# A change to a kernel

A Trainium2 kernel in raw Bass. Each change is traced through the code before it is run; then its result is given, and at the end why.

## The inputs

From the reference program:

~~~python
D_MODEL = 1024
BATCH = 1
SEQ = 256
DEPTH = 2
DEC_BATCH = 8
DEC_SEQ = 8
PAST_LEN = 2048
PAGE_SIZE = 128
MIX_WIDTH = D_MODEL
GLA_HEADS = 4
GLA_WIDTH = MIX_WIDTH // 2
GLA_DV = GLA_WIDTH // GLA_HEADS
GLA_DK = GLA_DV // 2
GLA_KW = GLA_HEADS * GLA_DK
GLA_RANK = 16
GLA_GATE_NORM = 16.0
GDN_HEADS = 4
GDN_WIDTH = MIX_WIDTH - GLA_WIDTH
GDN_DK = GDN_WIDTH // GDN_HEADS
GDN_DV = GDN_DK
CONV_W = 4
CHUNK = 64
PEER_HEADS = 8
PEER_QDIM = 256
PEER_HALF = PEER_QDIM // 2
N_KEYS = 128
N_EXPERTS = N_KEYS * N_KEYS
PEER_TOPK = 16
PEER_BLOCK = 256
PLE_DIM = 256
EPS = 1e-6
SPLIT_SIZES = (GLA_KW, GLA_KW, GLA_WIDTH, GLA_WIDTH, GLA_RANK, 3 * GDN_WIDTH, GDN_WIDTH, GDN_HEADS, GDN_HEADS)
IN_WIDTH = sum(SPLIT_SIZES)
kernel_name = 'hybrid_gla_gdn_peer_step'
~~~

## The kernel

This version passes the check below. Parts that the changes do not touch are left out, as marked.

~~~python
from contextlib import ExitStack
import concourse.bass as bass
from concourse import mybir
F32 = mybir.dt.float32
U32 = mybir.dt.uint32
ALU = mybir.AluOpType
ACT = mybir.ActivationFunctionType
AX = mybir.AxisListType.X
P = 128
EPS = 1e-6
GATE_NORM = 16.0
LOWEST = -3.0e38
TILES = 3
# ... lines 14 to 16 left out
TOPK = 16
G = 8
WCOLS = 256
RING = 5
BANK = 512
def hybrid_trunk(nc, x_prompt, x_sample, state_gla, state_gdn, state_conv, p_prompt, p_sample,
# ... lines 23 to 26 left out
    DEPTH, NB, HG, DK, DV = state_gla.shape
    HD = state_gdn.shape[2]
    SEQ, D = x_prompt.shape[1:]
# ... lines 30 to 32 left out
    KD = D // P
    NEXP = peer_u.shape[1]
    HP, NK = peer_sub_keys.shape[1], peer_sub_keys.shape[3]
# ... lines 36 to 49 left out
    STEPS = [HP, HP, HP // 2]
    NSTEP = sum(STEPS)
# ... lines 52 to 60 left out
    with ctx:
# ... lines 62 to 64 left out
        xn = sb("xn", [P, TILES, D])
        aT = sb("aT", [P, KD, TILES * P])
        wring = sb("wring", [P, RING, KD, WCOLS])
        par_rows = sb("par_rows", [P, P])
        par = sb("par", [P, 76])
        PAR_MIX, PAR_FFN, PAR_PLE, PAR_CONV, PAR_GLA, PAR_GDN, PAR_BG = 0, 8, 16, 24, 72, 73, 74
        gain_row = sb("gain_row", [P, D])
        bias_row = gain_row[0:1, :]
# ... lines 73 to 75 left out
        ones = sb("ones", [P, P])
# ... lines 77 to 88 left out
        ssq = sb("ssq", [P, 4])
        rstd = sb("rstd", [P, 4])
# ... lines 91 to 120 left out
        def view(off, *dims, rows=P):
            n = 1
            for d in dims:
                n *= d
            assert off + n <= ARENA, (off, dims)
            v = arena[0:rows, off:off + n]
            if len(dims) == 2:
                v = v.rearrange("p (a b) -> p a b", b=dims[1])
            elif len(dims) == 3:
                v = v.rearrange("p (a b c) -> p a b c", b=dims[1], c=dims[2])
            return v
# ... lines 132 to 169 left out
        def temp(i, which, rows=P):
# ... lines 171 to 185 left out
        SUM_BANK = [(6, 7, 6), (7, 7, 6)]
        OUT_UNITS = [(0, m) for m in range(4)] + [(i, m) for m in range(4) for i in (1, 2)]
        LAST_UNIT = [3, 10, 11]
        MIX_BANK = (3, 7, 6)
# ... lines 190 to 195 stand in the diff
        keys_n = view(0, 2 * HP, P)
        qT = view(26112, 2, TILES * P)
        scores = view(16384, NSTEP, 2, NK)
        keysT = view(21504, 2 * HP, NK)
        diag = view(23552, G, P)
        onehot = view(24576, 2, TOPK, TOPK)
        cand = view(25088, TOPK, TOPK)
        cand2 = view(25344, TOPK * TOPK)
# ... lines 204 to 209 stand in the diff
        HEADS = [1, 2, 3, 4, 5, 6, 7, 0]
        POS = {hd: n for n, hd in enumerate(HEADS)}
        pe_beside, act_beside, dve_beside = {}, {}, {}
        for n_, hd_ in enumerate(HEADS[2:]):
            a_ = 4 * n_
# ... lines 215 to 220 left out
        for i_ in range(2):
            b_ = PER_TILE * (i_ + 1)
            dve_beside[b_] = [("add", i_)]
            act_beside[b_ + 1] = [("square", i_)]
            dve_beside[b_ + 2] = [("mean", i_)]
            act_beside[b_ + 2] = [("root", i_)]
            dve_beside[b_ + 3] = [("scale", i_)]
            pe_beside[b_ + 3, 1] = [("turn", i_)]
            act_beside[b_ + 5] = [("turn", i_)]
            for m_, at_ in enumerate((6, 7, 10, 11)):
                pe_beside[b_ + at_, 0] = [("embed", i_, m_, 0)]
# ... lines 232 to 237 stand in the diff
            return ps[:, 4 + m if i == 2 else 6 + m % 2, 0:WCOLS]
        def emb_of(i, m):
            if i == 2:
                return ps[:, 2 + m // 2, WCOLS * (m % 2):WCOLS * (m % 2 + 1)]
            return ps[:, 6 + m % 2, WCOLS:2 * WCOLS]
# ... lines 243 to 246 left out
        def heads(n, rows=P, cols=P):
            return ps[0:rows, n, 0:NH * P].rearrange("p (a b) -> p a b", b=P)[:, :, 0:cols]
        def sem(name):
            return ctx.enter_context(nc.semaphore(name))
# ... lines 251 to 256 stand in the diff
            layer_sems.append(sem(name))
            return layer_sems[-1]
# ... lines 259 to 264 left out
        rows_loaded = lsem("rows_loaded")
# ... lines 266 to 270 left out
        par_ready = lsem("par_ready")
        pT_ready = lsem("pT_ready")
        hist_ready = lsem("hist_ready")
        sq_done = lsem("sq_done")
        var_ready = lsem("var_ready")
        std_ready = lsem("std_ready")
# ... lines 277 to 282 stand in the diff
        soft_ready = lsem("soft_ready")
        g_ready = lsem("g_ready")
# ... lines 285 to 308 left out
        tail_ready = lsem("tail_ready")
        conv_rows_ready = lsem("conv_rows_ready")
# ... lines 311 to 317 stand in the diff
        v2_T = lsem("v2_T")
        v2tok_ready = lsem("v2tok_ready")
# ... lines 320 to 367 left out
        idx_ready = lsem("idx_ready")
        x_ready = lsem("x_ready")
        u_loaded = [lsem(f"u_loaded{r}") for r in range(G)]
        v_loaded = [lsem(f"v_loaded{r}") for r in range(G)]
        u_free = lsem("u_free")
# ... lines 373 to 377 left out
        ple_mm = lsem("ple_mm")
        ple_sig = lsem("ple_sig")
        ple_done = lsem("ple_done")
        act_step = lsem("act_step")
        dve_step = lsem("dve_step")
# ... lines 383 to 388 left out
            def after(self, ins):
                self.n += 1
                ins.then_inc(self.own, 1)
            def settle(self):
                self.eng.wait_ge(self.own, self.n)
# ... lines 394 to 407 left out
        def _(sp):
            sp.dma_start(h[:, 0:2, :], xp).then_inc(x_loaded, 16)
            sp.dma_start(h[0:64, 2, :], xs).then_inc(x_loaded, 16)
            sp.dma_start(h[64:P, 2, :], xs).then_inc(x_loaded, 16)
            with sp.Fori(0, DEPTH) as layer:
# ... lines 413 to 423 left out
                sp.dma_start(ptok[:, 0:2, :], pp).then_inc(ptok_loaded, 16)
                sp.dma_start(ptok[0:64, 2, :], pz).then_inc(ptok_loaded, 16)
                sp.dma_start(ptok[64:P, 2, :], pz).then_inc(ptok_loaded, 16)
# ... lines 427 to 433 left out
                sp.dma_start(w_up[:, :], of(w_gla_up, layer)).then_inc(small_loaded, 16)
# ... lines 435 to 440 left out
                def load_block(n):
                    t, c = blocks[n]
                    if n >= B_PQ + RING:
                        sp.wait_ge(q_mm, 1 + 2 * (n - RING - B_PQ))
                    elif n >= RING:
                        sp.wait_ge(block_used, n - RING + 1)
                    sp.dma_start(wring[:, n % RING, :, :],
                                 t[bass.ds(layer, 1), :, c:c + WCOLS].rearrange(
# ... lines 449 to 451 left out
                sp.dma_start(gain_row[:, :], row(norm_ffn, layer).to_broadcast([P, D])
                             ).then_inc(rows_loaded, 16)
# ... lines 454 to 478 stand in the diff
            for t, value in ((ident, 0.0), (twin, 0.0), (ones, 1.0), (zero, 0.0), (incl64, 1.0),
                             (incl128, 1.0), (low128, 1.0), (sub16, 1.0), (incl8, 1.0), (low8, 1.0),
                             (same8, 1.0), (seqmask, 1.0), (half_of, 1.0), (reset, 1.0), (ba, 0.0), (gst, 0.0),
                             (eps, EPS), (table_base, 0.0), (hid, 0.0)):
# ... lines 483 to 513 left out
            with pool.Fori(0, DEPTH) as layer:
                pool.wait_ge(xT_done, 1)
# ... lines 516 to 587 left out
                for q4 in range(NQUAD):
                    step = q4 // 4
                    if q4 % 4 == 0:
                        pool.wait_ge(idx_ready, step + 1)
                    for n in range(Q4 * q4, Q4 * q4 + Q4):
                        at = idx_u[:, step % 3, n % TOPK:n % TOPK + 1]
                        pool.wait_ge(u_free, n + 1)
                        pool.indirect_dma_start(
                            urow[:, n % G, :], None, u_l,
                            bass.IndirectOffsetOnAxis(ap=at, axis=0)).then_inc(u_loaded[n % G], 16)
                    for n in range(Q4 * q4, Q4 * q4 + Q4):
                        at = idx_u[:, step % 3, n % TOPK:n % TOPK + 1]
                        pool.wait_ge(v_free, n + 1)
                        pool.indirect_dma_start(
                            vrow[:, n % G, :], None, v_l,
                            bass.IndirectOffsetOnAxis(ap=at, axis=0)).then_inc(v_loaded[n % G], 16)
                pool.wait_ge(u_free, G + NSTEP * TOPK)
                pool.wait_ge(v_free, G + NSTEP * TOPK)
# ... lines 606 to 621 left out
            return (0, 1, 2) if k < INNER else (0, 1)
        def evacuations(upto, who):
# ... lines 624 to 640 stand in the diff
                R = ROWS[i]
                act.wait_ge(go_mm if which == 0 else do_mm, n + 1)
                if which == 0:
                    act.wait_ge(att_ready, 3)
                act.activation(squares(which, i).rearrange("p (a b) -> p a b", b=R),
                               heads(3 + i, P, R), ACT.Square).then_inc(on_sq, 1)
            def out_log(which, n):
                i = ORDER[which][n]
                act.wait_ge(on_sum, TILES * which + n + 1)
                act.activation(squares(which, i), bank(SUM_BANK[which][n], cols=NH * ROWS[i]), ACT.Ln,
                               bias=eps[:, 0:1], scale=1.0 / P).then_inc(on_ln, 1)
            def out_inverse(which, n):
                act.wait_ge(on_ln, TILES * which + n + 1)
                v = squares(which, ORDER[which][n])
                act.activation(v, v, ACT.Exp, scale=-0.5).then_inc(on_inv, 1)
            def out_norm(which):
                for n in range(TILES):
                    out_square(which, n)
                for n in range(TILES):
                    out_log(which, n)
# ... lines 661 to 669 stand in the diff
                act.activation(pT[:, 1, :], ps[:, 6, 0:TILES * P], ACT.Copy).then_inc(pT_ready, 1)
                def conv_silu(f):
                    act.wait_ge(conv_done, f + 1)
                    act.activation(qkvc[:, f, :], qkvc[:, f, :], ACT.Silu).then_inc(qkv_act, 1)
                for n, (name, f, blk) in enumerate(units):
# ... lines 675 to 703 left out
                    if n == 5:
# ... lines 705 to 718 left out
                        act.activation(q_mid[:, :, :], q_mid[:, :, :], ACT.Ln,
                                       bias=ones[:, 0:1]).then_inc(gx_ready, 1)
                        act.activation(beta[:, :, :], ba[:, :, 0:HD], ACT.Sigmoid
                                       ).then_inc(soft_ready, 1)
                    if n == 14:
                        act.wait_ge(gst_ready, 1)
                        act.activation(eb[:, :, :], gst[:, :, :], ACT.Exp)
                        act.activation(kds[:, :, :], kds[:, :, :], ACT.Exp).then_inc(gst_exp, 1)
# ... lines 727 to 744 left out
                for m in range(5):
                    c = slice(512 * m, 512 * (m + 1))
                    act.activation(l2sq[:, c], qkvc[:, 0:2 * NH, :].rearrange("p a b -> p (a b)")[:, c],
                                   ACT.Square).then_inc(l2_sq, 1)
                for m in range(5):
                    act.wait_ge(l2_sum, m + 1)
                    act.activation(l2sq[:, 512 * m:512 * (m + 1)], bank(m % 3), ACT.Ln,
                                   bias=eps[:, 0:1]).then_inc(l2_ln, 1)
# ... lines 753 to 759 stand in the diff
                    act.activation(v2tok[0:ROWS[i], i, :], bank(i, ROWS[i]), ACT.Copy
                                   ).then_inc(v2tok_ready, 1)
                for i in range(TILES):
                    act.wait_ge(k2_T, i + 1)
                    act.activation(k2tok[0:ROWS[i], i, :], bank(i, ROWS[i]), ACT.Copy
# ... lines 765 to 769 left out
                for i in range(TILES):
                    R = ROWS[i]
                    act.wait_ge(dargs, i + 1)
                    act.activation(temp(i, 0, R)[:, :, 0:R], temp(i, 0, R)[:, :, 0:R], ACT.Exp,
                                   scale=-1.0)
# ... lines 775 to 787 left out
                for k, (to, _, _, who) in enumerate(solve):
                    for i in solve_tiles(k):
                        n += 1
                        if who == "act":
                            R = ROWS[i]
                            act.wait_ge(solve_mm, n)
                            act.activation(slot(to[i], R)[:, :, 0:R], heads(i + 3 * (k % 2), R, R),
                                           ACT.Copy).then_inc(solve_act, 1)
                for i in range(2):
                    act.wait_ge(y_mm, i + 1)
                    act.activation(temp(i, 0), heads(1), ACT.Copy).then_inc(y_out, 1)
                    if i == 0:
# ... lines 800 to 802 left out
                        act.activation(vnew(2, 64), heads(7, 64), ACT.Copy).then_inc(vs_ready, 1)
# ... lines 804 to 806 left out
                    act.activation(vnew(i), heads(2), ACT.Copy).then_inc(vn_ready, 1)
# ... lines 808 to 816 left out
                def softmax(step):
# ... lines 818 to 820 left out
                    act.activation(gexp[:, :], cv[:, :], ACT.Exp, bias=ncv[:, 0:1],
                                   accum_out=esum[:, 0:1]).then_inc(gate_exp, 1)
                def first_scores():
                    act.wait_ge(q_mm, 1)
                    act.activation(qT[:, :, 0:P], bank(4, cols=2 * P).rearrange(
                        "p (c t) -> p c t", c=2), ACT.Copy).then_inc(q_out, 1)
                    act.wait_ge(score_mm, 1)
                    act.activation(scores[:, 0:1, :, :].rearrange("p a b c -> p (a b c)"),
                                   ps[:, 4, 2 * P:2 * P + 2 * NK], ACT.Copy).then_inc(score_out, 1)
                def tile_root(i):
# ... lines 831 to 837 stand in the diff
                    act.wait_ge(xT_done, KD + i + 1)
                    for b in range(2):
                        ins = act.activation(aT[:, 4 * b:4 * b + 4, P * i:P * (i + 1)],
                                             heads(XT_BANK[i][b]), ACT.Copy)
                    ins.then_inc(aT_ready, 1)
                def gather_operand(i):
                    if i > 0:
                        act.wait_ge(u_free, G + TOPK * HP * i)
                    else:
                        act.wait_ge(score_out, 1)
                    act.activation(x_bank, xn[:, i, :], ACT.Copy).then_inc(x_ready, 1)
# ... lines 849 to 863 left out
                def score(hd):
# ... lines 865 to 870 left out
                    act.activation(scores[rows, s0:s0 + 1, :, :].rearrange(flat),
                                   score_of(2)[rows, :], ACT.Copy).then_inc(score_out, 1)
# ... lines 873 to 876 left out
                def square(i):
                    act.wait_ge(h_added, i + 1)
# ... lines 879 to 896 stand in the diff
                    if n >= 2:
                        act.wait_ge(ple_done, n - 1)
                    act.activation(sig[:, n % 2, :], gate_of(i, m), ACT.Sigmoid
                                   ).then_inc(ple_sig, 1)
                for q4 in range(NQUAD):
                    step, first = q4 // 4, Q4 * q4
                    unit = ident if step < 2 * HP else twin
                    c = slice(first % TOPK, first % TOPK + Q4)
                    act.wait_ge(u_free, G + first + Q4)
# ... lines 906 to 910 left out
                    for n in range(first, first + Q4):
                        act.wait_ge(v_free, n + 1)
                        act.activation(diag[:, n % G, :], unit[:, :], ACT.Copy,
                                       scale=wgt[:, step % 3, n % TOPK:n % TOPK + 1]
# ... lines 915 to 917 left out
                    for what, *of_ in act_beside.get(q4, ()):
                        if what == "query":
                            query(*of_)
                        elif what == "score":
                            score(*of_)
                        elif what == "square":
                            square(*of_)
                        elif what == "root":
# ... lines 926 to 961 stand in the diff
                return t[0:R, 0:R].unsqueeze(1).to_broadcast([R, NH, R])
            def per_head(t, R, n=P):
                return t.unsqueeze(2).to_broadcast([R, NH, n])
            def out_norm(which, own):
                gain = par[:, PAR_GLA + which:PAR_GLA + which + 1]
# ... lines 967 to 980 left out
            def pick_first(step, picks):
                s_ = scores[:, step, :, :]
                dve.wait_ge(score_out, 1 if step == 0 else POS[step] + 2 if step < HP else HP + 1)
# ... lines 984 to 1031 left out
            def pick_fourth_rest(step, picks):
# ... lines 1033 to 1044 left out
                if step >= 3:
                    dve.wait_ge(v_free, G + TOPK * (step - 2))
                dve.tensor_scalar(idx_u[:, step % 3, :], idx_f[:, :], table_base[:, 0:1], None,
                                  ALU.add).then_inc(idx_ready, 1)
# ... lines 1049 to 1069 left out
            def dots(q4):
                step = q4 // 4
                if q4 % PER_TILE == 0:
                    dve.wait_ge(x_ready, q4 // PER_TILE + 1)
                for n in range(Q4 * q4, Q4 * q4 + Q4):
                    k = n % TOPK
                    dve.wait_ge(u_loaded[n % G], (n // G + 1) * 16)
                    dve.tensor_tensor_reduce(
                        out=urow[:, n % G, :], in0=urow[:, n % G, :], in1=x_bank, scale=1.0,
                        scalar=0.0, op0=ALU.mult, op1=ALU.add,
                        accum_out=hid[:, step % 3, k:k + 1]).then_inc(u_free, 1)
# ... lines 1081 to 1085 left out
            def add_sum(i):
                dve.wait_ge(v_free, G + TOPK * sum(STEPS[:i + 1]))
                dve.tensor_tensor(h[:, i, :], h[:, i, :],
# ... lines 1089 to 1103 stand in the diff
                dve.wait_ge(ple_sig, n + 1)
# ... lines 1105 to 1115 stand in the diff
                for f in range(NC3):
                    ins = dve.tensor_copy(hv[:, f, :, 0:CONV_W - 1], ps[:, 4, 24 * f:24 * (f + 1)]
# ... lines 1118 to 1121 left out
                own.after(dve.tensor_tensor(ypos[:, :, :], ba[:, :, HD:2 * HD],
                                            ad[:, 1, :].unsqueeze(1).to_broadcast([P, TILES, HD]),
# ... lines 1124 to 1154 left out
                scale = float(DK) ** -0.5
# ... lines 1156 to 1206 left out
                for c in range(SEQ // GLA_CHUNK):
                    dve.wait_ge(gU_mm, c + 1)
                    at = GLA_CHUNK * (c + 1) - 1
                    for r in range(2):
                        for s_ in range(2):
# ... lines 1212 to 1215 left out
                            else:
                                ins = dve.scalar_tensor_tensor(
                                    gS[rows, r, :], gS[rows, r, :], e_all[rows, r, at:at + 1], u,
# ... lines 1219 to 1228 stand in the diff
                dve.sem_inc(qk_ready, 1)
                dve.wait_ge(gs_decayed, 1)
                gs4 = gSs[:, :, :].rearrange("p (b r) v -> p b r v", r=2)
                for n in range(8):
# ... lines 1233 to 1236 left out
                    dve.tensor_tensor(s_, s_, ps[rows, n % 3, :].rearrange("p (b v) -> p b v", b=4),
                                      ALU.add).then_inc(gs_add, 1)
# ... lines 1239 to 1303 left out
                for k, (to, _, _, who) in enumerate(solve):
                    for i in solve_tiles(k):
# ... lines 1306 to 1315 left out
                        if who == "+":
                            dve.tensor_tensor(t, src, t, ALU.add).then_inc(solve_dve, 1)
# ... lines 1318 to 1335 left out
                for n in range(12):
                    for j in (n,) if n < 5 else (5, 6, 7) if n == 5 else ():
# ... lines 1338 to 1340 left out
                        dve.tensor_tensor(s_, s_, bank(j % 3).rearrange("p (b v) -> p b v", b=4),
                                          ALU.add).then_inc(ds_add, 1)
# ... lines 1343 to 1347 left out
                    if n == LAST_UNIT[i]:
                        tile_rstd(i, i + 1, own)
                        if i == 0:
                            dve.wait_ge(rows_loaded, 16)
                        dve.scalar_tensor_tensor(xn[:, i, :], h[:, i, :], rstd[:, i:i + 1],
                                                 gain_row[:, :], ALU.mult, ALU.mult
                                                 ).then_inc(xn_ready, 1)
# ... lines 1355 to 1358 left out
                    if n == 6:
                        dve.sem_inc(u_free, G)
# ... lines 1361 to 1366 left out
                for q4 in range(NQUAD):
# ... lines 1368 to 1372 left out
                    if step < NSTEP:
                        pick_part(step, part, True, picks)
                    for what, i, *of_ in dve_beside.get(q4, ()):
                        if what == "add":
                            add_sum(i)
                        elif what == "mean":
# ... lines 1379 to 1417 stand in the diff
                                       xn[:, i, P * k:P * (k + 1)], ident[:, :])
                ins.then_inc(xT_done, 1)
            def arrived(n):
                pe.wait_ge(w_loaded[n % RING], 16 * (n // RING + 1))
            def product(out, n, c, cols, moving):
                for k in range(KD):
                    ins = mm(out, wring[:, n % RING, k, c:c + cols], moving(k), k == 0, k == KD - 1)
                return ins
            def out_sum(which, n):
                i = ORDER[which][n]
                pe.wait_ge(on_sq, TILES * which + n + 1)
                before = SUM_BANK[which][:n]
                if SUM_BANK[which][n] in before:
                    pe.wait_ge(on_ln, TILES * which + before.index(SUM_BANK[which][n]) + 1)
# ... lines 1432 to 1437 stand in the diff
                transpose_rows()
                pe.wait_ge(ptok_loaded, 48)
# ... lines 1440 to 1522 left out
                def l2_sums(pieces):
                    for m in pieces:
                        pe.wait_ge(l2_sq, m + 1)
                        if m >= 3:
                            pe.wait_ge(l2_ln, m - 2)
# ... lines 1528 to 1561 left out
                pe.wait_ge(l2_ln, 5)
# ... lines 1563 to 1714 left out
                for n in range(12):
# ... lines 1716 to 1746 left out
                        ins.then_inc(key_T, 1)
                    if n == 6:
# ... lines 1749 to 1758 stand in the diff
                        ins.then_inc(q_mm, 1)
                        pe.wait_ge(q_out, 1)
                        for c in range(2):
                            ins = mm(ps[:, 4, P * (2 + c):P * (3 + c)], qT[:, c, 0:P],
                                     keysT[:, c, :])
                        ins.then_inc(score_mm, 1)
# ... lines 1765 to 1773 stand in the diff
                        arrived(blk)
                    if part == 0 and POS[hd] > 0:
                        pe.wait_ge(q_out, 1 + 2 * (POS[hd] - 1) + c + 1)
                    for k in range(4 * part, 4 * part + 4):
                        ins = mm(ps[:, 6 + c, t0:NT], wring[:, blk % RING, k, P * c:P * (c + 1)],
                                 aT[:, k, t0:NT], k == 0, k == KD - 1)
                    if part == 1:
                        ins.then_inc(q_mm, 1)
                def score(hd):
                    pe.wait_ge(q_out, 1 + 2 * POS[hd] + 2)
                    pe.wait_ge(score_out, POS[hd] + 1)
                    for i in range(1 if hd == 0 else 0, TILES):
                        for c in range(2):
                            ins = mm(score_of(i)[:, P * c:P * (c + 1)],
                                     qT[:, c, P * i:P * (i + 1)], keysT[:, 2 * hd + c, :])
                    ins.then_inc(score_mm, 1)
                for hd in HEADS[:2]:
                    for c in range(2):
                        query(hd, c, 0)
# ... lines 1793 to 1824 stand in the diff
                           w_proj[:, k, WCOLS * m:WCOLS * (m + 1)], k == 0, k == KP - 1)
                def add_rows(first):
                    tile = first // (TOPK * HP)
                    for n in (first, first + 1):
                        pe.wait_ge(v_loaded[n % G], (n // G + 1) * 16)
                        pe.wait_ge(diag_ready, n + 1)
                        for m in range(2):
                            ins = mm(bank(ACC_BANK[tile] + m), diag[:, n % G, :],
# ... lines 1833 to 1835 left out
                for q4 in range(NQUAD):
                    if q4 == PER_TILE:
                        pe.wait_ge(score_out, HP + 1)
                    elif q4 == 2 * PER_TILE:
                        pe.wait_ge(h_added, 1)
                    for part in range(2):
                        add_rows(Q4 * q4 + 2 * part)
                        for what, *of_ in pe_beside.get((q4, part), ()):
                            if what == "query":
                                query(*of_)
                            elif what == "score":
                                score(*of_)
                            elif what == "turn":
                                turn(*of_)
                            else:
                                embed(*of_)
                    if q4 == NQUAD - 3:
# ... lines 1853 to 1858 stand in the diff
                    embed(2, m, 1)
                meet(pe, layer)
_INS = ["x_prompt", "x_sample", "state_gla", "state_gdn", "state_conv", "p_prompt", "p_sample",
        "norm_mix", "w_in", "w_gla_up", "b_gla_gate", "gla_norm", "conv_w", "gdn_a_log",
        "gdn_dt_bias", "gdn_norm", "w_out", "norm_ffn", "w_peer_q", "peer_sub_keys", "peer_u",
        "peer_v", "norm_ple", "w_ple_gate", "b_ple_gate", "w_ple_proj", "norm_final"]
# ... lines 1865 to 1892 left out
~~~

## The check

Each version is built for the chip and then run in the instruction-level simulator with its race detector on. The run must end, and the outputs must be finite and agree with the reference within bounds. A version can fail by a data race, a semaphore race, a deadlock, NaN or inf, wrong values, a read of memory that it has not written, or a refusal by the build. The simulator fills memory that was never written with NaN and refuses most reads of bytes that still belong to an earlier tile.

## Change 1, to the kernel above

~~~diff
--- before.py
+++ after.py
@@ -190,6 +190,7 @@
         KEY_BANK = (4, 0, 1, 2)
         XT_BANK = [(2, 4), (0, 1), (2, 3)]
         ACC_BANK = (0, 2, 0)
+        TURN_BANK = (6, 6, 0)
         oall = aT
         urow = view(0, G, D)
         vrow = view(G * D, G, D)
@@ -204,6 +205,7 @@
         s_cut = view(25856, 2, NK)
         w_proj = view(26880, KP, D)
         sig = view(26112, 2, WCOLS)
+        fin_row = view(16384, D)
         Q4 = 4
         NQUAD = NSTEP * TOPK // Q4
         PER_TILE = HP * TOPK // Q4
@@ -232,6 +234,11 @@
                 pe_beside[b_ + at_, 1] = [("embed", i_, m_, 1)]
                 act_beside[b_ + at_ + 2] = [("embed", i_, m_)]
                 dve_beside[b_ + at_ + 3] = [("embed", i_, m_)]
+        n_ = PER_TILE + 16
+        act_beside[n_] = [("next_square", 0)]
+        dve_beside[n_ + 1] = [("next_mean", 0)]
+        act_beside[n_ + 1] = [("next_root", 0)]
+        dve_beside[n_ + 2] = [("next_scale", 0)]
         ps = ctx.enter_context(nc.psum_tensor("ps", [P, 8, BANK], F32))
         x_bank = ps[:, 4:6, :].rearrange("p a b -> p (a b)")
         def gate_of(i, m):
@@ -251,6 +258,7 @@
         x_loaded, const_ready, layer_done, cleared = map(
             sem, ("x_loaded", "const_ready", "layer_done", "cleared"))
         y_stored = sem("y_stored")
+        start_norm = sem("start_norm")
         pool_made, met = map(sem, ("pool_made", "met"))
         layer_sems = []
         def lsem(name):
@@ -277,6 +285,7 @@
         xn_ready = lsem("xn_ready")
         xT_done = lsem("xT_done")
         aT_ready = lsem("aT_ready")
+        aT_half = lsem("aT_half")
         unit_mm = lsem("unit_mm")
         unit_out = lsem("unit_out")
         y_in = lsem("y_in")
@@ -311,7 +320,6 @@
         l2_sq = lsem("l2_sq")
         l2_sum = lsem("l2_sum")
         l2_ln = lsem("l2_ln")
-        l2_inv = lsem("l2_inv")
         qk_ready = lsem("qk_ready")
         k2_T = lsem("k2_T")
         k2tok_ready = lsem("k2tok_ready")
@@ -454,25 +462,28 @@
                 for n in range(RING, B_PQ + 2 * RING):
                     load_block(n)
                 sp.wait_ge(mix_add, 12)
-                sp.wait_ge(xn_ready, 2 * TILES)
+                sp.wait_ge(xn_ready, TILES)
                 sp.dma_start(bias_row, row(b_ple_gate, layer)).then_inc(rows_loaded, 16)
                 sp.dma_start(w_proj[:, :, :], w_ple_proj[bass.ds(layer, 1), :, :].rearrange(
                     "o (k p) n -> p (o k) n", p=P)).then_inc(wproj_loaded, 16)
                 for n in range(B_PQ + 2 * RING, len(blocks)):
                     load_block(n)
+                sp.wait_ge(idx_ready, HP)
+                sp.dma_start(fin_row, norm_final.rearrange("(o d) -> o d", o=1).to_broadcast([P, D])
+                             ).then_inc(rows_loaded, 16)
                 sp.drain().then_inc(layer_done, 1)
                 sp.wait_ge(layer_done, (layer + 1) * 5)
                 sp.sem_inc(met, 1)
                 sp.sem_clear(range(first, last + 1))
                 sp.drain().then_inc(cleared, 1)
-            sp.dma_start(gain_row[:, :], norm_final.rearrange("(o d) -> o d", o=1).to_broadcast([P, D])
-                         ).then_inc(rows_loaded, 16)
+            yp = y_prompt.rearrange("o (i p) d -> p (o i) d", p=P)
+            for i in range(2):
+                sp.wait_ge(xn_ready, i + 1)
+                sp.dma_start(yp[:, i, :], xn[:, i, :]).then_inc(y_stored, 16)
             sp.wait_ge(xn_ready, 3)
-            sp.dma_start(y_prompt.rearrange("o (i p) d -> p (o i) d", p=P), xn[:, 0:2, :]
-                         ).then_inc(y_stored, 16)
             sp.dma_start(y_sample.rearrange("b t d -> (b t) d"), xn[0:64, 2, :]
                          ).then_inc(y_stored, 16)
-            sp.wait_ge(y_stored, 32)
+            sp.wait_ge(y_stored, 48)
         @block.gpsimd
         def _(pool):
             made = Steps(pool, pool_made)
@@ -624,17 +635,12 @@
             return sum(len(solve_tiles(k)) for k in range(upto) if (solve[k][3] == "act") == (who == "act"))
         @block.scalar
         def _(act):
-            def norm(own):
-                for i in range(TILES):
-                    act.activation(xn[:, i, :], h[:, i, :], ACT.Square,
-                                   accum_out=ssq[:, i:i + 1]).then_inc(sq_done, 1)
-                act.wait_ge(var_ready, 1)
-                act.activation(rstd[:, 0:3], ssq[:, 0:3], ACT.Sqrt).then_inc(std_ready, 1)
+            def gained():
                 act.wait_ge(par_ready, 1)
-                for k in range(KD):
+                for k in range(0, KD, 2):
                     act.wait_ge(xT_done, k + 1)
                     g0 = PAR_MIX + k
-                    act.activation(aT[:, k, :], ps[:, k % 2, 0:TILES * P], ACT.Copy,
+                    act.activation(aT[:, k, :], ps[:, k % 4, 0:TILES * P], ACT.Copy,
                                    scale=par[:, g0:g0 + 1]).then_inc(aT_ready, 1)
             def out_square(which, n):
                 i = ORDER[which][n]
@@ -661,9 +667,14 @@
                 for n in range(TILES):
                     out_inverse(which, n)
             act.wait_ge(x_loaded, 48)
+            for i in range(TILES):
+                act.activation(xn[:, i, :], h[:, i, :], ACT.Square,
+                               accum_out=ssq[:, i:i + 1]).then_inc(start_norm, 1)
+            act.wait_ge(start_norm, 4)
+            act.activation(rstd[:, 0:3], ssq[:, 0:3], ACT.Sqrt).then_inc(start_norm, 1)
             with act.Fori(0, DEPTH) as layer:
                 own = Steps(act, act_step)
-                norm(own)
+                gained()
                 act.wait_ge(const_ready, 1)
                 act.wait_ge(first_T, 2)
                 act.activation(pT[:, 0, :], ps[:, 5, 0:TILES * P], ACT.Copy)
@@ -753,7 +764,7 @@
                 act.wait_ge(l2_ln, 5)
                 for s_ in range(2):
                     v = l2sq[:, NH * NT * s_:NH * NT * (s_ + 1)]
-                    act.activation(v, v, ACT.Exp, scale=-0.5).then_inc(l2_inv, 1)
+                    act.activation(v, v, ACT.Exp, scale=-0.5).then_inc(l2_ln, 1)
                 out_norm(0)
                 for i in range(TILES):
                     act.wait_ge(v2_T, i + 1)
@@ -831,7 +842,7 @@
                     act.wait_ge(mix_add, LAST_UNIT[i] + 1)
                     act.activation(xn[:, i, :], h[:, i, :], ACT.Square,
                                    accum_out=ssq[:, i:i + 1]).then_inc(sq_done, 1)
-                    act.wait_ge(var_ready, i + 2)
+                    act.wait_ge(var_ready, i + 1)
                     act.activation(rstd[:, i:i + 1], ssq[:, i:i + 1], ACT.Sqrt
                                    ).then_inc(std_ready, 1)
                 def tile_T(i):
@@ -879,18 +890,25 @@
                     act.activation(xn[:, i, :], h[:, i, :], ACT.Square,
                                    accum_out=ssq[:, i:i + 1]).then_inc(sq_done, 1)
                 def root(i):
-                    act.wait_ge(var_ready, 4 + i + 1)
+                    act.wait_ge(var_ready, TILES + 2 * i + 1)
                     act.activation(rstd[:, i:i + 1], ssq[:, i:i + 1], ACT.Sqrt
                                    ).then_inc(std_ready, 1)
                 def turn(i):
                     act.wait_ge(xT_done, KD + 3 + i + 1)
-                    for k in range(KD):
+                    for k in range(0, KD, 2 if i == 2 else 1):
                         g0 = PAR_PLE + k
                         ins = act.activation(
-                            aT[:, k, P * i:P * (i + 1)],
-                            ps[:, 6 + k // 4, P * (k % 4):P * (k % 4 + 1)], ACT.Copy,
-                            scale=par[:, g0:g0 + 1])
+                            aT[:, k, P * i:P * (i + 1)], heads(TURN_BANK[i] + k // 4)[:, k % 4, :],
+                            ACT.Copy, scale=par[:, g0:g0 + 1])
                     ins.then_inc(aT_ready, 1)
+                def next_square(i):
+                    act.wait_ge(ple_done, 4 * (i + 1))
+                    act.activation(xn[:, i, :], h[:, i, :], ACT.Square,
+                                   accum_out=ssq[:, i:i + 1]).then_inc(sq_done, 1)
+                def next_root(i):
+                    act.wait_ge(var_ready, TILES + 2 * i + 2)
+                    act.activation(rstd[:, i:i + 1], ssq[:, i:i + 1], ACT.Sqrt
+                                   ).then_inc(std_ready, 1)
                 def embed(i, m):
                     n = 4 * i + m
                     act.wait_ge(ple_mm, n + 1)
@@ -926,36 +944,36 @@
                             root(*of_)
                         elif what == "turn":
                             turn(*of_)
+                        elif what == "next_square":
+                            next_square(*of_)
+                        elif what == "next_root":
+                            next_root(*of_)
                         else:
                             embed(*of_)
+                next_square(1)
+                next_root(1)
                 square(2)
                 root(2)
                 turn(2)
                 for m in range(4):
                     embed(2, m)
+                next_square(2)
+                next_root(2)
                 meet(act, layer)
-            for i in range(TILES):
-                act.activation(xn[:, i, :], h[:, i, :], ACT.Square,
-                               accum_out=ssq[:, i:i + 1]).then_inc(sq_done, 1)
-            act.wait_ge(var_ready, 1)
-            act.activation(rstd[:, 0:3], ssq[:, 0:3], ACT.Sqrt).then_inc(std_ready, 1)
         @block.vector
         def _(dve):
-            def norm(own):
-                dve.wait_ge(sq_done, TILES)
-                dve.tensor_scalar(ssq[:, 0:3], ssq[:, 0:3], 1.0 / D, EPS, ALU.mult, ALU.add
-                                  ).then_inc(var_ready, 1)
-                dve.wait_ge(std_ready, 1)
-                own.after(dve.reciprocal(rstd[:, 0:3], rstd[:, 0:3]))
-                own.settle()
-                for i in range(TILES):
-                    dve.tensor_scalar(xn[:, i, :], h[:, i, :], rstd[:, i:i + 1], None, ALU.mult
-                                      ).then_inc(xn_ready, 1)
+            def gained():
+                dve.wait_ge(par_ready, 1)
+                for k in range(1, KD, 2):
+                    dve.wait_ge(xT_done, k + 1)
+                    g0 = PAR_MIX + k
+                    dve.tensor_scalar(aT[:, k, :], ps[:, k % 4, 0:TILES * P], par[:, g0:g0 + 1],
+                                      None, ALU.mult).then_inc(aT_half, 1)
             def tile_rstd(i, before, own):
-                dve.wait_ge(sq_done, before + 3)
+                dve.wait_ge(sq_done, before)
                 dve.tensor_scalar(ssq[:, i:i + 1], ssq[:, i:i + 1], 1.0 / D, EPS, ALU.mult,
                                   ALU.add).then_inc(var_ready, 1)
-                dve.wait_ge(std_ready, before + 1)
+                dve.wait_ge(std_ready, before)
                 own.after(dve.reciprocal(rstd[:, i:i + 1], rstd[:, i:i + 1]))
                 own.settle()
             def over_heads(t, R):
@@ -1089,15 +1107,32 @@
                                   ps[:, ACC_BANK[i]:ACC_BANK[i] + 2, :].rearrange("p a b -> p (a b)"),
                                   ALU.add).then_inc(h_added, 1)
             def mean(i):
-                dve.wait_ge(sq_done, TILES + i + 4)
+                dve.wait_ge(sq_done, TILES + 2 * i + 1)
                 dve.tensor_scalar(ssq[:, i:i + 1], ssq[:, i:i + 1], 1.0 / D, EPS, ALU.mult,
                                   ALU.add).then_inc(var_ready, 1)
             def rescale(i, own):
-                dve.wait_ge(std_ready, TILES + i + 2)
+                dve.wait_ge(std_ready, TILES + 2 * i + 1)
                 own.after(dve.reciprocal(rstd[:, i:i + 1], rstd[:, i:i + 1]))
                 own.settle()
                 dve.tensor_scalar(xn[:, i, :], h[:, i, :], rstd[:, i:i + 1], None, ALU.mult
                                   ).then_inc(xn_ready, 1)
+            def next_mean(i):
+                dve.wait_ge(sq_done, TILES + 2 * i + 2)
+                dve.tensor_scalar(ssq[:, i:i + 1], ssq[:, i:i + 1], 1.0 / D, EPS, ALU.mult,
+                                  ALU.add).then_inc(var_ready, 1)
+            def next_scale(i, own):
+                dve.wait_ge(std_ready, TILES + 2 * i + 2)
+                own.after(dve.reciprocal(rstd[:, i:i + 1], rstd[:, i:i + 1]))
+                own.settle()
+                dve.tensor_scalar(xn[:, i, :], h[:, i, :], rstd[:, i:i + 1], None, ALU.mult)
+            def turn_half():
+                dve.wait_ge(xT_done, KD + 2 * TILES)
+                for k in range(1, KD, 2):
+                    g0 = PAR_PLE + k
+                    ins = dve.tensor_scalar(
+                        aT[:, k, P * 2:P * 3], heads(TURN_BANK[2] + k // 4)[:, k % 4, :],
+                        par[:, g0:g0 + 1], None, ALU.mult)
+                ins.then_inc(aT_half, 1)
             def embed(i, m, own):
                 n = 4 * i + m
                 t, g_ = h[:, i, WCOLS * m:WCOLS * (m + 1)], sig[:, n % 2, :]
@@ -1105,11 +1140,20 @@
                 own.after(dve.tensor_tensor(g_, g_, emb_of(i, m), ALU.mult))
                 own.settle()
                 dve.tensor_tensor(t, t, g_, ALU.add).then_inc(ple_done, 1)
+            dve.wait_ge(start_norm, 3)
+            dve.tensor_scalar(ssq[:, 0:3], ssq[:, 0:3], 1.0 / D, EPS, ALU.mult, ALU.add
+                              ).then_inc(start_norm, 1)
+            dve.wait_ge(start_norm, 5)
+            dve.reciprocal(rstd[:, 0:3], rstd[:, 0:3]).then_inc(start_norm, 1)
+            dve.wait_ge(start_norm, 6)
+            for i in range(TILES):
+                dve.tensor_scalar(xn[:, i, :], h[:, i, :], rstd[:, i:i + 1], None, ALU.mult
+                                  ).then_inc(start_norm, 1)
             with dve.Fori(0, DEPTH) as layer:
                 own, picks = Steps(dve, dve_step), Steps(dve, pick_step)
                 dve.wait_ge(first_T, 1)
                 dve.tensor_copy(par[:, :], ps[:, 7, 0:76]).then_inc(par_ready, 1)
-                norm(own)
+                gained()
                 dve.wait_ge(const_ready, 1)
                 dve.wait_ge(first_T, 3)
                 hv = halo[:, :, :].rearrange("p f (b t) -> p f b t", b=NB)
@@ -1219,10 +1263,10 @@
                                     ALU.mult, ALU.add)
                     ins.then_inc(gS_ready, 1)
                 inv = l2sq[:, :].rearrange("p (a b) -> p a b", b=NT)
-                dve.wait_ge(l2_inv, 1)
+                dve.wait_ge(l2_ln, 6)
                 dve.scalar_tensor_tensor(qkvc[:, 0:NH, :], qkvc[:, 0:NH, :], float(P) ** -0.5,
                                          inv[:, 0:NH, :], ALU.mult, ALU.mult)
-                dve.wait_ge(l2_inv, 2)
+                dve.wait_ge(l2_ln, 7)
                 own.after(dve.tensor_tensor(qkvc[:, NH:2 * NH, :], qkvc[:, NH:2 * NH, :],
                                             inv[:, NH:2 * NH, :], ALU.mult))
                 own.settle()
@@ -1379,39 +1423,41 @@
                             mean(i)
                         elif what == "scale":
                             rescale(i, own)
+                        elif what == "next_mean":
+                            next_mean(i)
+                        elif what == "next_scale":
+                            next_scale(i, own)
                         else:
                             embed(i, *of_, own)
+                next_mean(1)
+                next_scale(1, own)
                 add_sum(2)
                 mean(2)
                 rescale(2, own)
+                turn_half()
                 for m in range(4):
                     embed(2, m, own)
+                next_mean(2)
+                next_scale(2, own)
+                dve.wait_ge(rows_loaded, 48)
                 dve.tensor_scalar(table_base[:, :], table_base[:, :], float(NEXP), None, ALU.add)
                 meet(dve, layer)
-            dve.wait_ge(sq_done, 3)
-            dve.tensor_scalar(ssq[:, 0:3], ssq[:, 0:3], 1.0 / D, EPS, ALU.mult, ALU.add
-                              ).then_inc(var_ready, 1)
-            dve.wait_ge(std_ready, 1)
-            dve.wait_ge(rows_loaded, 16)
-            dve.reciprocal(rstd[:, 0:3], rstd[:, 0:3]).then_inc(dve_step, 1)
-            dve.wait_ge(dve_step, 1)
             for i in range(TILES):
-                dve.scalar_tensor_tensor(xn[:, i, :], h[:, i, :], rstd[:, i:i + 1], gain_row[:, :],
-                                         ALU.mult, ALU.mult).then_inc(xn_ready, 1)
+                dve.tensor_tensor(xn[:, i, :], xn[:, i, :], fin_row, ALU.mult).then_inc(xn_ready, 1)
         @block.tensor
         def _(pe):
             def mm(out, lhsT, rhs, start=True, stop=True):
                 return pe.matmul(out, lhsT, rhs, start=start, stop=stop, skip_group_check=True)
             def transpose_rows():
-                pe.wait_ge(xn_ready, TILES)
                 for k in range(KD):
-                    if k >= 2:
-                        pe.wait_ge(aT_ready, k - 1)
+                    if k >= 4:
+                        pe.wait_ge(aT_half if k % 2 else aT_ready, k // 2 - 1)
                     for i in range(TILES):
-                        ins = pe.transpose(ps[:, k % 2, P * i:P * (i + 1)],
+                        ins = pe.transpose(ps[:, k % 4, P * i:P * (i + 1)],
                                            xn[:, i, P * k:P * (k + 1)], ident[:, :])
                     ins.then_inc(xT_done, 1)
-                pe.wait_ge(aT_ready, KD)
+                pe.wait_ge(aT_ready, KD // 2)
+                pe.wait_ge(aT_half, KD // 2)
             def transpose_tile(i, banks):
                 for k in range(KD):
                     ins = pe.transpose(heads(banks[k // 4])[:, k % 4, :],
@@ -1432,6 +1478,7 @@
                 mm(bank(SUM_BANK[which][n], cols=NH * ROWS[i]), ones[:, :], squares(which, i)
                    ).then_inc(on_sum, 1)
             pe.wait_ge(const_ready, 1)
+            pe.wait_ge(start_norm, 9)
             with pe.Fori(0, DEPTH) as layer:
                 pe.wait_ge(par_loaded, 7 * 16)
                 pe.transpose(ps[:, 7, 0:76], par_rows[0:76, :], ident[0:76, 0:76]).then_inc(first_T, 1)
@@ -1749,10 +1796,10 @@
                         pe.sem_inc(v_free, G)
                         pe.wait_ge(ds_add, 8)
                         pe.wait_ge(key_out, 1)
-                        pe.wait_ge(xn_ready, TILES + 1)
+                        pe.wait_ge(xn_ready, 1)
                         transpose_tile(0, XT_BANK[0])
                         arrived(B_PQ)
-                        pe.wait_ge(aT_ready, KD + 1)
+                        pe.wait_ge(aT_ready, KD // 2 + 1)
                         for c in range(2):
                             ins = product(ps[:, 4, P * c:P * (c + 1)], B_PQ, P * c, P,
                                           lambda k: aT[:, k, 0:P])
@@ -1765,9 +1812,9 @@
                 pe.wait_ge(score_out, 1)
                 pe.wait_ge(key_out, 4)
                 for i in (1, 2):
-                    pe.wait_ge(xn_ready, TILES + i + 1)
+                    pe.wait_ge(xn_ready, i + 1)
                     transpose_tile(i, XT_BANK[i])
-                pe.wait_ge(aT_ready, KD + 3)
+                pe.wait_ge(aT_ready, KD // 2 + 3)
                 def query(hd, c, part):
                     blk, t0 = B_PQ + 1 + POS[hd], P if hd == 0 else 0
                     if part == 0 and c == 0:
@@ -1793,32 +1840,35 @@
                         query(hd, c, 1)
                     score(hd)
                 def turn(i):
-                    pe.wait_ge(xn_ready, 2 * TILES + i + 1)
+                    pe.wait_ge(xn_ready, TILES + i + 1)
                     if i > 0:
                         pe.wait_ge(ple_done, 4 * i)
                     else:
                         pe.wait_ge(q_out, 1 + 2 * HP)
-                    transpose_tile(i, (6, 7))
+                    transpose_tile(i, (TURN_BANK[i], TURN_BANK[i] + 1))
                 def embed(i, m, part):
                     n, blk = 4 * i + m, B_PLE + m
                     if part == 0:
                         if i == 0:
                             arrived(blk)
                         if m == 0:
-                            pe.wait_ge(aT_ready, KD + 3 + i + 1)
+                            pe.wait_ge(aT_ready, KD // 2 + 3 + i + 1)
                             pe.wait_ge(wproj_loaded, 16)
                             pe.wait_ge(rows_loaded, 32)
                         if i < 2:
                             if n >= 2:
                                 pe.wait_ge(ple_done, n - 1)
                             project(i, m)
-                        mm(gate_of(i, m), ones[0:1, :], bias_row[:, WCOLS * m:WCOLS * (m + 1)],
-                           True, False)
+                            offset(i, m)
+                        elif m == 0:
+                            pe.wait_ge(aT_half, KD // 2 + 1)
                     for k in range(2) if part == 0 else range(2, KD):
                         ins = mm(gate_of(i, m), aT[:, k, P * i:P * (i + 1)],
                                  wring[:, blk % RING, k, :], False, k == KD - 1)
                     if part == 1:
                         ins.then_inc(ple_mm, 1)
+                def offset(i, m):
+                    mm(gate_of(i, m), ones[0:1, :], bias_row[:, WCOLS * m:WCOLS * (m + 1)], True, False)
                 def project(i, m):
                     for k in range(KP):
                         mm(emb_of(i, m), pT[:, k, P * i:P * (i + 1)],
@@ -1853,6 +1903,10 @@
                         pe.wait_ge(h_added, 2)
                         for m in range(4):
                             project(2, m)
+                pe.wait_ge(u_free, G + NSTEP * TOPK)
+                pe.wait_ge(ple_done, 8)
+                for m in range(4):
+                    offset(2, m)
                 turn(2)
                 for m in range(4):
                     embed(2, m, 0)
~~~

### Trace

1. Hunks in order.
- `TURN_BANK = (6, 6, 0)`: tile 2's turn moves to PSUM banks 0, 1.
- `fin_row = view(16384, D)`: arena 16384..17407.
- `next_*` entries: ACT quads 48, 49; DVE quads 49, 50.
- New `start_norm` and `aT_half`; `l2_inv` removed.
- SP: `xn_ready` wait 6→3; `fin_row` DMA on `rows_loaded`; three stores, `y_stored` 48.
- ACT: `norm` becomes `gained` (even k, banks k%4); start norm before the loop; Exp increments `l2_ln`; new `var_ready` counts; `turn(2)` takes even k; `next_square`, `next_root`; final norm removed.
- DVE: `gained` (odd k); new counts; `next_mean`, `next_scale`, `turn_half`; start norm; waits on `l2_ln` 6, 7 and `rows_loaded` 48; final multiply by `fin_row`.
- PE: four-bank `transpose_rows`; `start_norm` 9; new counts; `offset` split out, four `offset(2, m)` before `turn(2)`.

2. Constants. HP = 8, KD = 8, NSTEP = 20, NQUAD = 80, PER_TILE = 32.

3. `start_norm`. ACT's squares give 1..3. DVE waits 3 and gives 4. ACT waits 4 and gives 5. DVE waits 5 and gives 6, then waits 6 and gives 7..9. PE waits 9. Every value has a single possible source, and ACT's `x_loaded` 48 wait reaches DVE's read of `h` through this chain.

4. `transpose_rows` and `gained`. k = 0..7 use banks 0,1,2,3,0,1,2,3. ACT reads banks 0 and 2, DVE banks 1 and 3, so the readers never share a bank. Reuse waits `k // 2 - 1`: k=4 waits `aT_ready` 1 (k=0), k=5 `aT_half` 1 (k=1), k=6 `aT_ready` 2 (k=2), k=7 `aT_half` 2 (k=3). The closing waits of 4 and 4 cover all eight copies. DVE waits `par_ready` 1 on its own copy before using `par` as a pointer scalar.

5. Counts per layer.
- `aT_ready`: 4 after `gained`, 5..7 from `tile_T`, 8..10 from `turn`. PE waits 5, 7 and 8+i, which match.
- `xn_ready`: 1..3 from the FFN norm, 4..6 from `rescale`. PE waits 1, 2, 3 and 4+i; SP waits 3.
- `sq_done`, `var_ready`, `std_ready`: 1..3 from `tile_root`, then square(0) = 4 (quad 33), next_square(0) = 5 (quad 48), square(1) = 6 (quad 65), next_square(1) = 7, square(2) = 8, next_square(2) = 9. `TILES + 2*i + 1` gives 4, 6, 8 and `TILES + 2*i + 2` gives 5, 7, 9.
- `aT_half`: 4, then 5 from `turn_half`; PE waits `KD // 2 + 1` = 5.

6. Dictionary keys. For b_ = 32 the printed ACT keys are 33, 34, 37, 40, 41, 44, 45 and the DVE keys are 32, 34, 35, 41, 42, 45, 46. Keys 48, 49 and 50 overwrite none of these. Lines 215 to 220 are left out.

7. `l2_ln`. Ln gives 1..5, then ACT waits 5 and the two Exp give 6, 7. The Trainium skill, "PSUM — Partial Sum Buffer", calls ScalarE's queue strict FIFO. The ACT wait for 5 keeps the Exp increments out of the PE waits of 5 and below.

8. `next_square(i)` overwrites `xn[:, i]` and `ssq[:, i]` after `ple_done` 4(i+1). That count follows embed, which follows `aT_ready` 8+i, which follows the transposes that read `xn`. `ple_done` 4 comes at quad 46, 8 at quad 78 and 12 in the tail, each without needing a later ACT instruction, so no cycle forms. `next_scale`'s write of `xn` has no increment. Its readers come after `meet`, whose body is left out.

9. `fin_row` bytes. `scores` holds 256 floats per step from 16384, so `fin_row` covers steps 0..3. SP waits `idx_ready` 8, by which time picks 0..7 have been made. Step 7's pick waits `score_out` POS[7]+2 = 8. The one later score is head 0 with tiles 1 and 2 only. The ACT side of `score` is partly left out. DVE's `rows_loaded` 48 wait covers the read after the loop. `vrow` ends at 16384, so it does not overlap.

10. `rows_loaded` now takes three DMAs per layer: `gain_row` (16), `bias_row` (16) and `fin_row` (16). DVE waits 16 before any `xn_ready`, and `bias_row` is issued after `xn_ready` 3, so the value 16 belongs to the first DMA alone. PE keeps `pe.wait_ge(rows_loaded, 32)` in `embed` at m == 0, first met at quad 32+6 = 38, before `offset(0, 0)` reads `bias_row`. Before the change only two DMAs existed inside the layer, so 32 meant both.

11. Is the `bias_row` DMA known to be complete before `fin_row` is issued? Between them SP issues `w_proj`, runs `load_block(n)` for n ≥ B_PQ+10, and waits `idx_ready` 8.
- `load_block` waits on `q_mm`, starting at 1+2·5 = 11. These counts come from the query matmuls, which do not pass a `rows_loaded` 32 wait.
- `idx_ready` 8 comes early. Pool waits `idx_ready` step+1 for quad 4·step, so 8 is needed for quad 28 and 10 for quad 36. It therefore precedes PE's quad 38 and cannot depend on PE's wait there.
- No printed line has SP wait on `rows_loaded`.

Both DMAs can be in flight on one semaphore. The Trainium skill, "DMA: Bandwidth & Descriptors", states that completion is not FIFO per issuing engine, and that with a shared semaphore a later DMA's increments can fill the count of an earlier one. The wait for 32 can be met by `bias_row`, by `fin_row` or by a mix of the two. Finding: an ambiguous wait at layer 0, quad 38.

12. `offset(2, m)` writes banks 4..7. `u_free` G+320 frees `x_bank` (banks 4, 5) and `ple_done` 8 frees banks 6, 7. Each offset starts its own bank, and the transposes now go to banks 0, 1, so the written-bits survive until `embed(2, m, ·)` accumulates. Banks 0, 1 are `ACC_BANK[2]`; `turn(2)` waits `xn_ready` 6, whose `rescale(2)` needs `std_ready` 8, which follows `h_added` 3 from `add_sum(2)`.

13. Readers of turn 2. ACT waits `xT_done` KD+3+2+1 = 14 and reads `heads(0 + k // 4)[:, k % 4]` for k = 0, 2 (bank 0) and 4, 6 (bank 1). DVE waits KD+2·TILES = 14 and reads k = 1, 3 (bank 0) and 5, 7 (bank 1). Both cover all partitions, are released by the same count, and have no wait between them. The PSUM page cited in step 7 records a collision for a ScalarE read against a VectorE read of one bank and quadrant, even at disjoint columns. Finding: a bank conflict at the end of layer 0.

14. Operands. The new DVE instructions have at most one PSUM input, fp32, with an SBUF pointer scalar. The final multiply has two SBUF inputs starting at partition 0. After the clear, `xn_ready` 1..3 gates the three stores, totalling 48. All are legal.

15. Weighing. Two faults stand in the printed lines. The `rows_loaded` wait of step 11 is unordered on every schedule and is met at quad 38 of layer 0. The bank conflict of step 13 comes after quad 79. The first could instead be reported as a data race on `bias_row`, and if it goes unreported the bank conflict is next. The forecast is a failure, first by a semaphore race on `rows_loaded`.

Verdict before the run: it fails with a semaphore race (chance of passing: 10 in 100).

### Result

The version failed with a semaphore race.

~~~text
SemaphoreRace: PE (I-8828) waits for semaphore $114 rows_loaded >= 32, which can be met by SP (I-278) (incremented it to 32) and also by SP (I-291) (incremented it to 48): on hardware the wait may pass after either.
~~~

## Trying a fix

Step 11 found this: PE (I-8828) is the wait for 32, SP (I-278) the `bias_row` DMA, SP (I-291) `fin_row`. SP must see `rows_loaded` 32 before issuing `fin_row`; the shared semaphore then suffices. Step 13's bank sharing is mended too, by splitting turn 2 by bank.

~~~diff
--- before.py
+++ after.py
@@ -470,4 +470,5 @@
                     load_block(n)
                 sp.wait_ge(idx_ready, HP)
+                sp.wait_ge(rows_loaded, 32)
                 sp.dma_start(fin_row, norm_final.rearrange("(o d) -> o d", o=1).to_broadcast([P, D])
                              ).then_inc(rows_loaded, 16)
@@ -896,5 +897,5 @@
                 def turn(i):
                     act.wait_ge(xT_done, KD + 3 + i + 1)
-                    for k in range(0, KD, 2 if i == 2 else 1):
+                    for k in range(KD // 2 if i == 2 else KD):
                         g0 = PAR_PLE + k
                         ins = act.activation(
@@ -1128,5 +1129,5 @@
             def turn_half():
                 dve.wait_ge(xT_done, KD + 2 * TILES)
-                for k in range(1, KD, 2):
+                for k in range(KD // 2, KD):
                     g0 = PAR_PLE + k
                     ins = dve.tensor_scalar(
~~~

The increment to 48 now follows SP's wait, which follows both DMAs that make 32, so PE's wait has one meaning. SP waits only for DMAs already issued, so no cycle forms. In turn 2, ACT reads bank 0 and DVE bank 1; together they still write all eight slices, and PE's two counts stay. The remaining risk is a later fault hidden by this one, such as `fin_row` over `scores` or the unprinted body of `meet`. Chance of passing: 82 in 100.

The patched version passed the check.

The pass confirms that the three hunks together remove the reported race; it was not run on a chip. The added `sp.wait_ge(rows_loaded, 32)` cures it. It gives up only the overlap of `fin_row` with the `bias_row` DMA; the `gain_row` DMA had completed before `xn_ready` reached 3. A semaphore of its own for `fin_row`, if one is free, is another place to mend. The `rows_loaded` hunk was not run without the two hunks for turn 2, so whether the check would have reported the bank conflict is not shown.

## Why change 1 failed

The rule comes from the Trainium skill, "DMA: Bandwidth & Descriptors": completion is not FIFO per issuing engine, and a later DMA's increments can fill an earlier one's count. Before the change only two DMAs raised the semaphore within a layer, so 32 meant both.

Whether a chip would read stale `norm_ffn` values is not shown: PE first waits on `wproj_loaded`, whose DMA SP issues after `bias_row`.

The trace in hindsight. Steps 10 and 11 decided it, and their finding of the ambiguous wait holds. The message settles step 15's doubt: the report is the ambiguous wait, not a data race on `bias_row`. Step 13's bank conflict lies later in the layer and was not reported, so no run confirms it; the patched version splits those reads by bank. Steps 6, 8 and 9 rested on left-out lines, as they said. Step 11's list of SP's waits rested on the printed branch of `load_block`, with `blocks` left out, and step 2's HP = 8 rested on `PEER_HEADS`, since the shape of `peer_sub_keys` is not printed.

To carry over. When a change adds an increment to a semaphore that already has a wait for a count below the new total, check that the new increment is ordered after that wait, or after the increments that the wait counts.
